# A change to a kernel

A Trainium2 kernel in raw Bass for eight cores. Each change is traced through the code before it is run; then its result is given, and at the end why.

## The inputs

From the reference program:

~~~python
D_MODEL = 1024
BATCH = 1
SEQ = 4096
DEPTH = 1
GRID_W = 64
CTX_LEN = 256
D_MIX = D_MODEL
D_A = D_MIX // 2
D_B = D_MIX - D_A
CHUNK = 128
SGU_GROUPS = 4
SGU_CH = D_A // SGU_GROUPS
NA_HEAD_DIM = 64
NA_HEADS = D_B // NA_HEAD_DIM
WIN_R = 8
WIN_C = 16
D_IN = 3 * D_A + 4 * D_B
BRANCH_WIDTHS = (D_A, D_A, D_A, D_B, D_B, D_B, D_B)
SPLIT_POINTS = tuple(int(s) for s in np.cumsum(BRANCH_WIDTHS)[:-1])
KV_START = 3 * D_A + D_B
KV_END = 3 * D_A + 3 * D_B
EPS = 1e-6
NEG_INF = -1e30
kernel_name = "hybrid_sgu_natten_prefix_block"
_drawn_inputs = setup_inputs
def setup_inputs(seed: int = 0) -> dict:
    key = jax.random.key(seed)
    ks = jax.random.split(key, 16)
    f32 = jnp.float32
    nrm = lambda k, shape: jax.random.normal(k, shape, dtype=f32)
    return {
        "x": nrm(ks[0], (BATCH, SEQ, D_MODEL)),
        "c": nrm(ks[1], (BATCH, D_MODEL)),
        "ctx": nrm(ks[2], (BATCH, CTX_LEN, D_MODEL)),
        "c_ctx": nrm(ks[3], (D_MODEL,)),
        "w_ada": nrm(ks[4], (DEPTH, D_MODEL, 3 * D_MODEL)) * (0.5 * D_MODEL ** -0.5),
        "b_ada": nrm(ks[5], (DEPTH, 3 * D_MODEL)) * 0.02,
        "norm_g": 1.0 + 0.02 * nrm(ks[6], (DEPTH, D_MODEL)),
        "w_in": nrm(ks[7], (DEPTH, D_MODEL, D_IN)) * D_MODEL ** -0.5,
        "sgu_norm_g": 1.0 + 0.02 * nrm(ks[8], (DEPTH, D_A)),
        "w_spatial": nrm(ks[9], (DEPTH, SGU_GROUPS, CHUNK, CHUNK)) * CHUNK ** -0.5,
        "b_spatial": nrm(ks[10], (DEPTH, SGU_GROUPS, CHUNK)) * 0.02,
        "q_norm_g": 1.0 + 0.02 * nrm(ks[11], (DEPTH, NA_HEAD_DIM)),
        "k_norm_g": 1.0 + 0.02 * nrm(ks[12], (DEPTH, NA_HEAD_DIM)),
        "rpb": nrm(ks[13], (DEPTH, NA_HEADS, 2 * WIN_R - 1, 2 * WIN_C - 1)) * 0.02,
        "w_out": nrm(ks[14], (DEPTH, D_MIX, D_MODEL)) * D_MIX ** -0.5,
    }
def setup_inputs(seed=0):
    import zlib
    import numpy as np
    out = dict(_drawn_inputs(seed))
    spreads = {}
    factors = {'ctx': 5.773,
     'b_ada': 6.379,
     'norm_g': 8.0,
     'sgu_norm_g': 8.0,
     'b_spatial': 8.0,
     'q_norm_g': 8.0,
     'k_norm_g': 8.0,
     'rpb': 8.0}
    for name, (base, spread) in spreads.items():
        noise = np.random.default_rng([zlib.crc32(name.encode()), seed]).standard_normal(out[name].shape)
        drawn = base * np.exp(spread * noise) if base else spread * noise
        out[name] = __import__('jax').numpy.asarray(drawn.astype(out[name].dtype))
    for name, factor in factors.items():
        out[name] = (out[name] * factor).astype(out[name].dtype)
    return out
~~~

## The kernel

This version passes the check below. Parts that the changes do not touch are left out, as marked.

~~~python
from contextlib import ExitStack
import numpy as np
import concourse.bass as bass
from concourse import mybir
F32 = mybir.dt.float32
F32R = mybir.dt.float32r
ACT = mybir.ActivationFunctionType
ALU = mybir.AluOpType
AX = mybir.AxisListType
CORES = 8
P = 128
D = 1024
KT = D // P
SEQ, CTX = 4096, 256
DA = 512
GROUPS = 4
H, DH = 8, 64
GW = 64
ROWS = SEQ // GW // CORES
OWN = ROWS * GW
OT = OWN // P
WR, WC = 8, 16
RPR, RPC = 2 * WR - 1, 2 * WC - 1
SLOTS = 2 * ROWS
LT = SLOTS * GW // P
TILES = LT + CTX // P
GR, HC = 4, 32
NG = OWN // P
KR, KC = GR + WR - 1, HC + WC // 2
LAT = KR * KC
KEYS = LAT + CTX
CR = 3
CHUNKS = [(r * KC, min(CR, KR - r) * KC) for r in range(0, KR, CR)] + [(LAT, P), (LAT + P, P)]
LC = len(CHUNKS) - 2
TR = KR + GR - 1
TPAD = HC - WC // 2
TW = RPC + 2 * TPAD + 1
ITEMS = NG * H
EPS = 1e-6
MASKED = 1e30
HIGHEST = 3.0e38
FIRST = OT
# ... lines 43 to 49 stand in the diff
SRING = 4
PARTS = ((0, 0), (0, 1), (1, 0))
V_STORES = 4
NKV, NIN, NW = 2 * KT, 7 * KT, 9 * KT
C_NORM, C_SHIFT, C_SCALE, C_GATE, C_COND, C_GQ, C_GK, NCOL = (*(i * KT for i in range(5)), 6 * KT, 6 * KT + 1, 6 * KT + 2)
SLOT_OF = [GR + 2 * i for i in range(OT)] + [0, 2, GR + ROWS, GR + ROWS + 2]
# ... lines 56 to 61 stand in the diff
B_SCORE = (2, 0)
# ... lines 63 to 68 stand in the diff
def k_bank(t):
    return FIRST_K[t] if t < FIRST else (7 if t % 2 else 5)
# ... lines 71 to 74 left out
    return late.index((t, job)) if (t, job) in late else t - 1 if job == "k" else None
def turn_bank(t):
    return B_TURN[(t + 1) % 3]
def build_program(nc):
# ... lines 79 to 85 left out
    wmod_d = inp("w_mod", [KT, P, 2 * D])
# ... lines 87 to 95 left out
    table_d = nc.dram_tensor("bias_tables", [NG, HC, H * TR, KC], F32, kind="Internal").ap()
    es = ExitStack()
    def sb(name, shape, dt=F32, stack=es):
        return stack.enter_context(nc.sbuf_tensor(name, shape, dt))
    def overlay(name, *stages):
        made, most = [], 0
        for stage in stages:
            with ExitStack() as here:
                made.append([sb(n, s, dt, here) for n, s, dt in stage])
            most = max(most, sum(int(np.prod(s[1:])) for _, s, _ in stage))
        sb(name, [P, most])
        return made
    def sem(name):
        return es.enter_context(nc.semaphore(name))
    ident = sb("ident", [P, P])
# ... lines 111 to 113 left out
    cond_tanh, pick = sb("cond_tanh", [P, 2 * KT]), sb("pick", [P, 2])
    gq = sb("gq_scaled", [P, 1])
    a_col, b_col = (sb(n, [P, 2, KT]) for n in ("a_col", "b_col"))
    minus_half, ones = sb("minus_half", [P, 16]), sb("ones", [P, 2])
# ... lines 118 to 121 left out
    bias, mask = [sb(f"bias{i}", [P, KEYS]) for i in range(BRING)], [sb(f"mask{i}", [P, LAT]) for i in range(2)]
    w_a = sb("w_a", [P, KT, 2, DA], F32R)
    raw = [sb(f"w_raw{i}", [P, DA]) for i in range(RAW)]
# ... lines 125 to 145 stand in the diff
        [("x_cols", [P, KT, P], F32), ("hf0", [P, GROUPS * P], F32), ("hf1", [P, GROUPS * P], F32)]
        + [(n, [P, KT, P], F32R) for n in ("s_hi0", "s_hi1", "s_lo0", "s_lo1")]
        + [("v_sb0", [P, DA], F32), ("v_sb1", [P, DA], F32)],
        [("spread_pad", [P, OT * DA], F32), ("gate_cond", [P, D], F32), ("gate_tanh", [P, D], F32),
         ("branch_pad", [P, 2 * OWN], F32), ("w_gate0", [P, D], F32), ("w_gate1", [P, D], F32)],
# ... lines 151 to 169 stand in the diff
    gate_cond_in = sem("gate_cond_in")
    x_in = [sem(f"x_in{i}") for i in range(2)]
    x_first_in = [sem(f"x_first_in{i}") for i in range(KT // 2)]
    wmod_in = [sem(f"w_mod_in{i}") for i in range(3)]
    raw_in = [sem(f"w_raw_in{i}") for i in range(RAW)]
# ... lines 175 to 178 left out
    bias_in = [sem(f"bias_in{i}") for i in range(BRING)]
# ... lines 180 to 183 left out
        sem(n) for n in ("consts_ready", "cond_tanhed", "cond_cleared", "cond_made", "picked", "pick_made"))
    mods_summed, mods_taken, mods_turned, cols_made = (
        sem(n) for n in ("mods_summed", "mods_taken", "mods_turned", "cols_made"))
# ... lines 187 to 195 stand in the diff
    squared, summed, meaned, rooted, qk_normed = (sem("qk_squared"), sem("qk_summed"), sem("qk_meaned"),
                                                  sem("qk_rooted"), sem("qk_normed"))
# ... lines 198 to 204 left out
    branch_used = sem("branch_used")
    ga_done, ga_tanhed, ga_silued, outa_made, outa_rounded = (
        sem("ga_done"), sem("ga_tanhed"), sem("ga_silued"), sem("outa_made"), sem("outa_rounded"))
    gate_tanhed, gate_cond_ready, gate_used, gate_summed, gate_spread, gate_made = (
        sem(n) for n in ("gate_tanhed", "gate_cond_ready", "gate_used", "gate_summed",
                         "gate_spread", "gate_made"))
# ... lines 211 to 226 left out
    def split_count(n):
# ... lines 228 to 234 stand in the diff
        ks = slice(4 * half, 4 * half + 4)
        return s_hi[t % 2][:, ks], s_lo[t % 2][:, ks]
    def three_products(bank, left, right, first, last):
        nc.tensor.matmul(bank, left[0], right[0], start=first, stop=False)
        nc.tensor.matmul(bank, left[0], right[1], start=False, stop=False)
        return nc.tensor.matmul(bank, left[1], right[0], start=False, stop=last)
    def key_places(t):
        at = SLOT_OF[t] * GW if t < LT else SLOTS * GW + (t - LT) * P
        hi, lo = (k_T[:, part, :, at:at + P] for part in range(2))
        return banks[:, turn_bank(t)].rearrange("p (h c) -> p h c", h=H // 2), hi, lo
    def query_piece(t, row):
        groups, at = slice(t // 2 * 2, t // 2 * 2 + 2), slice(2 * (t % 2) + row, P, GR)
        src = banks[:, TOK_BANKS[t]].rearrange("p (h r b c) -> p h r b c", h=H // 2, r=2, b=2)[:, :, row]
        return src, *(q[:, part, :, groups, at] for part in range(2))
    def group_tokens(ap, g):
        rg, half = divmod(g, 2)
        rows = ap[:, :, rg * GR * GW:(rg + 1) * GR * GW].rearrange("p a (r c) -> p a r c", c=GW)
        return rows[:, :, :, half * HC:(half + 1) * HC]
    with es, nc.Block() as block:
        @block.sync
        def _(sp):
            def load_x(t):
                if t >= FIRST + 2:
                    sp.wait_ge(x_squared, t - FIRST - 1)
                sp.dma_start(x_place(t)[:], x_d[t]).then_inc(x_arrived(t)[0], 16)
            def load_first(i):
                sp.dma_start(x_T[:, 2 * i:2 * i + 2].rearrange("p k c -> p (k c)"), x_first_d[i]
                             ).then_inc(x_first_in[i], 16)
            def load_columns(t):
                if t > FIRST:
                    sp.wait_ge(h_made, h_seq(t, 0))
# ... lines 266 to 273 stand in the diff
                sp.dma_start(raw[n % RAW][:], w_d[n]).then_inc(raw_in[n % RAW], 16)
            def store_v(t):
                sp.wait_ge(v_copied, t + 1)
                for half in range(2):
# ... lines 278 to 292 stand in the diff
            load_x(FIRST + 2)
# ... lines 294 to 296 left out
            for t in range(LATE, TILES):
# ... lines 298 to 303 left out
                if t - LATE < NG:
                    g = t - LATE
                    at = g // 2 * (H * TR * TW) + TPAD + WC - 1 - g % 2 * (WC // 2)
# ... lines 307 to 317 left out
            for b in range(2):
                sp.wait_ge(v_out[b], V_STORES * 16 * LT // 2)
            def load_gate(k):
                if k >= 2:
                    sp.wait_ge(gate_used, k - 1)
                sp.dma_start(w_gate[k % 2][:], wgate_d[k]).then_inc(wgate_in[k % 2], 16)
            def load_values(g, j):
                if g == 0 and j == 0:
# ... lines 326 to 332 stand in the diff
                rows = slice(GR * rg + CR * j, GR * rg + min(CR * (j + 1), KR))
                sp.dma_start(v_win[g % 2][j][0:CHUNKS[j][1], :], v_d[half, rows].rearrange("r c d -> (r c) d")
                             ).then_inc(vwin_in[g % 2][j], 16)
            def load_bias(t):
                if t >= BRING:
                    sp.wait_ge(added, t - BRING + 1)
                g, h = divmod(t, H)
                rows = bass.AP(table_d.tensor, (g * HC * H * TR + h * TR + GR - 1) * KC,
# ... lines 341 to 352 left out
            for n in range(NKV + KT, NIN):
# ... lines 354 to 356 left out
                if n == first_u:
                    sp.wait_ge(table_out, 16 * NG)
# ... lines 359 to 362 left out
                if n == first_u + BRING + 2:
                    load_mask(1)
                if n >= NIN - LC:
# ... lines 366 to 384 stand in the diff
            for n in range(NIN + KT + RAW, NW):
                load_w(n)
            for r in range(2 * OT):
                i, half = divmod(r, 2)
                sp.wait_ge(result_ready, r + 1)
# ... lines 390 to 394 left out
        def _(pool):
# ... lines 396 to 425 left out
            def split_w(n):
                pool.wait_ge(w_hi, n + 1)
                w = w_slot(n)
                nc.gpsimd.tensor_tensor(w[:, 1, :], raw[n % RAW][:], w[:, 0, :].bitcast(F32), ALU.subtract
                                        ).then_inc(w_split_pool, 1)
# ... lines 431 to 438 left out
            def mask_bias(t):
                g, b = t // H, t % BRING
                pool.wait_ge(bias_in[b], 16 * (t // BRING + 1))
# ... lines 442 to 455 stand in the diff
            def spread_rstd(t):
# ... lines 457 to 461 left out
            def tile_product(t, bank, weights, k):
                rows = slice(t * P, (t + 1) * P) if t < OT else slice(0, P)
# ... lines 464 to 466 left out
            def turn_heads(i, bank):
                pe.wait_ge(qk_normed, i + 1)
                for k in range(H // 2):
                    at = slice(k * P, (k + 1) * P)
                    last = nc.tensor.transpose(banks[:, bank, at], qkn[i % 2][:, at], ident[:])
                last.then_inc(turned, 1)
            def turn_keys(t):
# ... lines 474 to 478 left out
                    pe.wait_ge(turned_split, t - 2)
# ... lines 480 to 509 stand in the diff
            for t in range(FIRST):
                last = nc.tensor.transpose(banks[:, B_FIRST, t * P:(t + 1) * P],
# ... lines 512 to 530 stand in the diff
                pe.wait_ge(qk_normed, t - 1 if t >= FIRST + 2 else FIRST_K.index(k_bank(t)) + 1)
                for k in range(KT):
                    last = tile_product(t, k_bank(t), w_a, k)
# ... lines 534 to 609 left out
            def score(u):
                g, pair = divmod(u, PAIRS)
                rg, half = divmod(g, 2)
                if u:
                    pe.wait_ge(added, 2 * u)
                else:
                    pe.wait_ge(ua_gelued, GROUPS)
                    pe.wait_ge(turned_split, TILES + OT)
                    pe.wait_ge(gate_made, 1)
                latent = [k_T[:, part, pair, 0:SLOTS * GW].rearrange("p (r c) -> p r c", c=GW)[
                    :, GR * rg:GR * rg + KR, half * TPAD:half * TPAD + KC] for part in range(2)]
                context = [k_T[:, part, pair, SLOTS * GW:] for part in range(2)]
                for keys, first, size in ((latent, -LAT, LAT), (context, 0, CTX)):
                    for q_part, k_part in PARTS:
                        for parity in range(2):
                            rows = slice(parity * DH, (parity + 1) * DH)
                            at = B_SCORE[parity] * DA + DA + first
                            last = nc.tensor.matmul(bank_pairs[:, at:at + size], q[rows, q_part, pair, g, :],
                                                    keys[k_part][rows], start=(q_part + k_part == 0), stop=(q_part == 1))
                last.then_inc(scored, 1)
            def turn_probs(t):
                pe.wait_ge(exped, t + 1)
                if t == 0:
                    pe.wait_ge(ga_silued, 2)
                else:
                    pe.wait_ge(p_copied_a, t)
                    pe.wait_ge(p_copied_d, t)
                for j, (first, n) in enumerate(CHUNKS):
                    at = B_PT * DA + j * P
                    last = nc.tensor.transpose(bank_pairs[0:n, at:at + P], scores[t % SRING][:, first:first + n], ident[:])
                last.then_inc(p_turned, 1)
# ... lines 641 to 671 left out
            def out_products(i, half, second):
                rows = slice(i * P, (i + 1) * P)
# ... lines 674 to 685 left out
            def between_gates(step):
                if step == 2:
# ... lines 688 to 698 stand in the diff
                if u % PAIRS == 0:
                    turn_denominators(u // PAIRS - 1)
            turn_probs(ITEMS - 2)
            pe.wait_ge(added, ITEMS)
            pe.wait_ge(branch_used, 2 * GROUPS)
# ... lines 704 to 723 left out
        def _(act):
            def round_w(n):
                act.wait_ge(raw_in[n % RAW], 16 * (n // RAW + 1))
                if n >= NKV + KT:
                    before, k = divmod(n - NKV - KT, KT)
                    if k < KT - 1 or n >= NIN + KT:
                        act.wait_ge(w_used, (KT - 1) * before + k + 1)
                    else:
                        act.wait_ge((q_done, gb_done, va_done, ua_done, ga_done)[before], GROUPS)
                elif n >= NKV:
                    act.wait_ge(k_done, TILES)
                nc.scalar.activation(w_slot(n)[:, 0, :], raw[n % RAW][:], ACT.Copy).then_inc(w_hi, 1)
# ... lines 736 to 741 left out
            def take_mods(j):
# ... lines 743 to 758 stand in the diff
                act.wait_ge(cols_made, j + 1)
                nc.scalar.activation(act_hi[:, j, 0:FIRST * P], x_T[:, j], ACT.Identity, scale=a_col[:, 0, j:j + 1],
                                     bias=b_col[:, 0, j:j + 1]).then_inc(h_rounded, 1)
            def round_h(t, half):
# ... lines 763 to 766 left out
                for k in range(4):
                    j, at = 4 * half + k, slice(k * P, (k + 1) * P)
# ... lines 769 to 781 left out
            def copy_v(t):
# ... lines 783 to 785 left out
                nc.scalar.activation(v_sb[t % 2][:] if t < LT else v_ctx[:, t - LT, :], banks[:, v_bank(t)],
                                     ACT.Copy).then_inc(v_copied, 1)
            def round_keys(t):
                act.wait_ge(turned, t + 1)
                src, hi, _ = key_places(t)
                nc.scalar.activation(hi, src, ACT.Identity, scale=cols[:, C_GK:C_GK + 1]).then_inc(turned_hi, 1)
            def round_queries(t):
                act.wait_ge(turned, TILES + t + 1)
                for row in range(2):
# ... lines 795 to 813 stand in the diff
            square_heads(1)
# ... lines 815 to 889 left out
            def exp_item(t):
                act.wait_ge(added, t + 1)
                g, h = divmod(t, H)
                if g >= 2 and h == 0:
                    act.wait_ge(recip_ready, g - 1)
                s = t % SRING
                nc.scalar.activation(scores[s][:], scores[s][:], ACT.Exp, scale=-1.0,
                                     bias=least[:, s:s + 1], accum_out=den[:, g % 2, h:h + 1]
# ... lines 898 to 906 stand in the diff
                                     banks[0:rows, B_PT].rearrange("p (j c) -> p j c", j=LC), ACT.Copy
                                     ).then_inc(p_copied_a, 1)
            def tanh_gate(c):
                act.wait_ge(ga_done, c + 1)
                act.wait_ge(branch_used, c + 1)
                nc.scalar.activation(branch[c][:], banks[:, TOK_BANKS[c]], ACT.Tanh, scale=0.5
                                     ).then_inc(ga_tanhed, 1)
            def round_outa(c):
# ... lines 915 to 934 stand in the diff
                    nc.scalar.activation(group_tokens(act_hi[:, 4:8], g), group_tokens(sg_T[:], g), ACT.Copy
                                         ).then_inc(outb_rounded, 1)
            act.wait_ge(outb_made, NG)
# ... lines 938 to 942 left out
        def _(dve):
            def split_w(n):
                dve.wait_ge(w_hi, n + 1)
                w = w_slot(n)
                nc.vector.tensor_tensor(w[:, 1, :], raw[n % RAW][:], w[:, 0, :].bitcast(F32), ALU.subtract
                                        ).then_inc(w_split, 1)
# ... lines 949 to 991 left out
            def split_keys(t):
                src, hi, lo = key_places(t)
                dve.wait_ge(turned_hi, t + 1)
                nc.vector.scalar_tensor_tensor(
                    out=lo, in0=src, scalar=cols[:, C_GK:C_GK + 1], in1=hi.bitcast(F32),
                    op0=ALU.mult, op1=ALU.subtract).then_inc(turned_split, 1)
            def split_queries(t):
                dve.wait_ge(turned_hi, TILES + t + 1)
                for row in range(2):
                    src, hi, lo = query_piece(t, row)
                    for b in range(2):
                        last = nc.vector.scalar_tensor_tensor(
                            out=lo[:, :, b], in0=src[:, :, b], scalar=gq[:], in1=hi[:, :, b].bitcast(F32),
# ... lines 1005 to 1027 stand in the diff
                nc.vector.tensor_scalar(hf[j % 2][:], x_T[:, j], a_col[:, 0, j:j + 1], b_col[:, 0, j:j + 1],
                                        ALU.mult, ALU.add).then_inc(h_made, 1)
                dve.wait_ge(h_made, j + 1)
# ... lines 1031 to 1036 stand in the diff
            nc.vector.scalar_tensor_tensor(out=cond_st[:, :, 0:2].rearrange("p k c -> p c k"), in0=halves(cond_tanh[:]),
                                           scalar=1.0, in1=halves(cols[:, C_COND:C_COND + 2 * KT]), op0=ALU.add,
                                           op1=ALU.mult).then_inc(cond_made, 1)
# ... lines 1040 to 1043 left out
            nc.vector.tensor_scalar(pick[:], pick[:], 0.5, None, ALU.mult).then_inc(pick_made, 1)
            dve.wait_ge(cols_in, 16)
# ... lines 1046 to 1065 stand in the diff
            mean_x(FIRST)
            mean_x(FIRST + 1)
# ... lines 1068 to 1188 left out
            def add_bias(t):
                dve.wait_ge(scored, t // 2 + 1)
                dve.wait_ge(bias_ready, t + 1)
                if t == 0:
                    dve.wait_ge(bias_cleared, BRING)
                if t >= SRING:
                    dve.wait_ge(p_turned, t - SRING + 1)
                at, s = B_SCORE[t % 2] * DA + DA - LAT, t % SRING
                nc.vector.tensor_tensor_reduce(
                    out=scores[s][:], in0=bank_pairs[:, at:at + KEYS], in1=bias[t % BRING][:], scale=1.0,
                    scalar=HIGHEST, op0=ALU.add, op1=ALU.min, accum_out=least[:, s:s + 1]
# ... lines 1200 to 1208 stand in the diff
                                      ).then_inc(p_copied_d, 1)
            def silu_gate(c):
                dve.wait_ge(ga_tanhed, c + 1)
                nc.vector.scalar_tensor_tensor(out=branch[c][:], in0=branch[c][:], scalar=1.0,
                                               in1=banks[:, TOK_BANKS[c]], op0=ALU.add, op1=ALU.mult
                                               ).then_inc(ga_silued, 1)
            def split_outa(c):
# ... lines 1216 to 1231 stand in the diff
                    dve.wait_ge(recip_turned, g)
# ... lines 1233 to 1243 left out
            def gate_outputs(g):
# ... lines 1245 to 1247 left out
                nc.vector.tensor_tensor(out, by_group(B_O[g % 2]), out, ALU.mult).then_inc(outb_made, 1)
            def split_outputs(g):
                dve.wait_ge(outb_rounded, g + 1)
# ... lines 1251 to 1264 stand in the diff
                    gate_outputs(t // H - 1)
# ... lines 1266 to 1273 left out
            for r in range(2 * OT):
                i, half = divmod(r, 2)
                at = slice(half * DA, (half + 1) * DA)
# ... lines 1277 to 1289 left out
    rows = SEQ // GW
# ... lines 1291 to 1317 left out
    both = lambda v: np.tile(f(v)[0], 2)[:, None]
# ... lines 1319 to 1322 left out
    w_mod = f(w_ada)[0][:, :2 * D].reshape(KT, P, 2, KT, P).transpose(3, 1, 0, 2, 4).reshape(KT, P, 2 * D)
# ... lines 1324 to 1327 left out
    weights = np.concatenate([np.stack([k_b, v_b], axis=1).reshape(2 * KT, P, DA), q_b, g_b, v_a, u_a, g_a, out])
# ... lines 1329 to 1336 left out
    for core in range(CORES):
        slots = [SLOT_OF[t] + r for t in range(LT) for r in range(2)]
        tiles = x2[[grid_row(core, s) for s in slots]].reshape(LT, P, D)
        rows = np.concatenate([tiles, ctx2])
# ... lines 1341 to 1352 left out
~~~

## The check

Each version is built for the chip and then run in the instruction-level simulator with its race detector on. The run must end, and the outputs must be finite and agree with the reference within bounds. A version can fail by a data race, a semaphore race, a deadlock, NaN or inf, wrong values, a read of memory that it has not written, or a refusal by the build. The simulator fills memory that was never written with NaN and refuses most reads of bytes that still belong to an earlier tile.

## Change 1, to the kernel above

~~~diff
--- before.py
+++ after.py
@@ -43,7 +43,7 @@
 LATE = FIRST - 1
 RAW = 4
 EARLY_SUMS = 2
-LATE_WEIGHTS = 7
+RAMP = 6
 BRING = 4
 PAIRS = 8 // 2
 PRING = 4
@@ -56,6 +56,7 @@
 B_MOD, QUADS = 4, 4
 B_SUMS, B_FIRST = (0, 1, 2, 3), 5
 B_RSTD = 4
+WARM_UP, WARM_ON = 36, 8
 B_TURN = (1, 2, 3)
 FIRST_K, FIRST_V = (7, 5, 0, 1), (6, 2, 3)
 COL_BANKS, TOK_BANKS = (0, 1, 2, 3), (4, 5, 6, 7)
@@ -63,6 +64,8 @@
 B_PT, B_O = 4, (6, 7)
 B_OUT = ((2, 3), (0, 1), (4, 5), (6, 7))
 HALF = KT // 2
+GROUPED = ((0,), (1,), (2, 3), (4, 5), (6, 7))
+SUM_AT = {0: 1, 1: 1, 3: 0, 5: 0}
 STEPS = [[(k, c) for c in range(4)] for k in range(HALF)] + [[(k, c) for k in range(HALF, KT)] for c in range(4)]
 QUERY_TURNS = {0: (0, 1), 1: (2,), 3: (3,)}
 POOL_SPLITS = range(NKV + 2 * KT, NKV + 3 * KT)
@@ -125,21 +128,22 @@
     act_hi, act_lo = sb("act_hi", [P, KT, OWN], F32R), sb("act_lo", [P, KT, OWN], F32R)
     v_ctx = sb("v_ctx", [P, CTX // P, DA])
     gate_bc = sb("gate_bc", [P, D])
-    (*w_mod, x_T), (k_T,) = overlay(
-        "at_keys", [(f"w_mod{i}", [P, KT, 2 * P], F32) for i in range(3)] + [("x_T", [P, KT, FIRST * P], F32)],
+    (w_mod, x_T), (k_T,) = overlay(
+        "at_keys", [("mod_blocks", [P, 3, KT, 2 * P], F32), ("x_T", [P, KT, FIRST * P], F32)],
         [("k_T", [P, 2, H // 2, SLOTS * GW + CTX], F32R)])
-    (w_b,), (q, *more_scores), out_bufs = overlay(
+    (w_b,), (q, *more), out_bufs = overlay(
         "at_queries", [("w_b", [P, KT, 2, DA], F32R)],
-        [("q", [P, 2, H // 2, NG, P], F32R)] + [(f"scores{i}", [P, KEYS], F32) for i in range(2, SRING)],
+        [("q", [P, 2, H // 2, NG, P], F32R)] + [(f"scores{i}", [P, KEYS], F32) for i in range(2, SRING)]
+        + [(f"p_T{i}", [P, len(CHUNKS), P], F32) for i in range(2)],
         [(f"x_res{i}", [P, D], F32) for i in range(OT)] + [(f"result{i}", [P, DA], F32) for i in range(4)])
     x_res, result = out_bufs[:OT], out_bufs[OT:]
     x_t, (sg_T,) = overlay("at_silu", [(f"x_t{i}", [P, D], F32) for i in range(2)],
                            [("silu_gT", [P, GROUPS, OWN], F32)])
     (cond_st, *mod_part), (qkn0, qkn1, _, squares), at_scores = overlay(
-        "at_scores", [("cond_st", [P, KT, P // QUADS], F32)] + [(f"mod_part{i}", [P, 2 * P], F32) for i in range(2)],
+        "at_scores", [("cond_st", [P, KT, P // QUADS], F32)] + [(f"mod_part{i}", [P, 4 * P], F32) for i in range(2)],
         [("qkn0", [P, DA], F32), ("qkn1", [P, DA], F32), ("context_pad", [P, D], F32), ("squares", [P, DA], F32)],
         [(f"scores{i}", [P, KEYS], F32) for i in range(2)])
-    qkn, scores = (qkn0, qkn1), (*at_scores, *more_scores)
+    qkn, scores = (qkn0, qkn1), (*at_scores, *more[:2])
     (_, squares_T, rstd_bc), streaming, spreading, gating, attending = overlay(
         "at_stream",
         [("first_pad", [P, 2 * D], F32), ("squares_T", [P, KT, FIRST * P], F32), ("rstd_bc", [P, FIRST * P], F32)],
@@ -151,19 +155,18 @@
         [("v_gate", [P, OT, DA], F32), ("mixed", [P, GROUPS, OWN], F32)]
         + [(f"branch{c}", [P, OWN], F32) for c in range(GROUPS)],
         [(f"v_win{i}", [P, DA], F32) for i in range(LC)]
-        + [("p_T0", [P, len(CHUNKS), P], F32), ("p_T1", [P, len(CHUNKS), P], F32)]
         + [(f"v_win{LC + i}", [P, DA], F32) for i in range(LC)]
-        + [("stream_pad", [P, DA], F32), ("rden", [P, DA], F32)])
+        + [("stream_pad", [P, GROUPS * OWN], F32), ("rden", [P, DA], F32)])
     x_cols, hf0, hf1, s_hi0, s_hi1, s_lo0, s_lo1, v_sb0, v_sb1 = streaming
     hf, s_hi, s_lo, v_sb = (hf0, hf1), (s_hi0, s_hi1), (s_lo0, s_lo1), (v_sb0, v_sb1)
     gate_cond, gate_tanh, w_gate = spreading[1], spreading[2], spreading[4:6]
     v_gate, mixed, branch = gating[0], gating[1], gating[2:]
-    p_T, v_win, rden = attending[LC:LC + 2], (attending[:LC], attending[LC + 2:LC + 2 + LC]), attending[-1]
+    v_win, rden = (attending[:LC], attending[LC:2 * LC]), attending[-1]
     (junk,), (ws_T, bs_bc, sgu_bc), late_p_T = overlay(
         "at_spatial", [("junk", [P, D], F32)],
         [("ws_T", [P, GROUPS, P], F32), ("bs_bc", [P, GROUPS, P], F32), ("sgu_bc", [P, DA], F32)],
         [(f"p_T{i}", [P, len(CHUNKS), P], F32) for i in (2, 3)])
-    p_T = (*late_p_T, *p_T)
+    p_T = (*late_p_T, *more[2:])
     banks = es.enter_context(nc.psum_tensor("banks", [P, 8, DA], F32))
     bank_pairs = banks[:].rearrange("p b c -> p (b c)")
     cols_in, spatial_in = sem("cols_in"), sem("spatial_in")
@@ -187,9 +190,8 @@
     w_hi, w_split, w_split_pool, w_used = sem("w_hi"), sem("w_split"), sem("w_split_pool"), sem("w_used")
     x_squared, x_meaned, x_rooted = sem("x_squared"), sem("x_meaned"), sem("x_rooted")
     columns_in, rstd_spread = sem("x_columns_in"), sem("x_rstd_spread")
-    ones_ready, even_squared, odd_squared, pair_added, first_summed, first_meaned, first_rooted = (
-        sem(n) for n in ("ones_ready", "even_squared", "odd_squared", "pair_added", "first_summed", "first_meaned",
-                         "first_rooted"))
+    ones_ready, first_squared, first_added, first_summed, first_meaned, first_rooted = (
+        sem(n) for n in ("ones_ready", "first_squared", "first_added", "first_summed", "first_meaned", "first_rooted"))
     first_spread, first_taken, x_scaled = sem("first_spread"), sem("first_taken"), sem("x_scaled")
     h_made, h_rounded, h_split = sem("h_made"), sem("h_rounded"), sem("h_split")
     k_done, v_done, q_done = sem("k_done"), sem("v_done"), sem("q_done")
@@ -228,7 +230,12 @@
         if n in POOL_SPLITS:
             return w_split_pool, n - POOL_SPLITS.start + 1
         return w_split, n + 1 - (len(POOL_SPLITS) if n >= POOL_SPLITS.stop else 0)
-    mod_places = banks[:, B_MOD, 2 * P:2 * P + 2], banks[:, B_MOD, 2 * P + 2:2 * P + 4]
+    def group_of(j):
+        return next(i for i, group in enumerate(GROUPED) if j in group)
+    def mod_places(j):
+        at = 4 * GROUPED[group_of(j)].index(j)
+        return banks[:, B_MOD, at:at + 2], banks[:, B_MOD, at + 2:at + 4]
+    late_splits = {RAMP + 2 + 2 * k: NIN + RAW + k for k in range(2 * HALF)}
     def h_seq(t, half):
         return KT + 2 * (t - FIRST) + half
     def h_parts(t, half):
@@ -266,8 +273,8 @@
                 sp.dma_start(x_cols[:], x_cols_d[t - FIRST]).then_inc(columns_in, 16)
             def load_mod(j):
                 if j >= 3:
-                    sp.wait_ge(mods_summed, j - 2)
-                sp.dma_start(w_mod[j % 3][:].rearrange("p k c -> p (k c)"), wmod_d[j]).then_inc(wmod_in[j % 3], 16)
+                    sp.wait_ge(mods_summed, group_of(j - 3) + 1)
+                sp.dma_start(w_mod[:, j % 3].rearrange("p k c -> p (k c)"), wmod_d[j]).then_inc(wmod_in[j % 3], 16)
             def load_w(n):
                 if n >= RAW:
                     sp.wait_ge(*split_count(n - RAW))
@@ -278,15 +285,24 @@
                     for r in range(2):
                         at = r * GW + half * TPAD
                         sp.dma_start(v_d[half, SLOT_OF[t] + r], v_sb[t % 2][at:at + KC, :]).then_inc(v_out[t % 2], 16)
+            for i in range(2):
+                load_first(i)
             sp.dma_start(cols[:], cols_d).then_inc(cols_in, 16)
-            for i in range(KT // 2):
+            for i in range(2, KT // 2):
                 load_first(i)
             load_mod(0)
-            for j in range(KT):
-                load_w(2 * j)
-                load_w(2 * j + 1)
-                if j + 1 < KT:
-                    load_mod(j + 1)
+            for n in range(2):
+                load_w(n)
+            load_mod(1)
+            for n in range(2, 4):
+                load_w(n)
+            load_mod(2)
+            for j in range(3, KT):
+                load_mod(j)
+                load_w(2 * j - 2)
+                load_w(2 * j - 1)
+            for n in range(2 * KT - 2, 2 * KT):
+                load_w(n)
             load_x(FIRST)
             load_columns(FIRST)
             load_x(FIRST + 1)
@@ -326,7 +342,6 @@
                     sp.wait_ge(mix_done, OT)
                 elif g == 1 and j == 0:
                     sp.wait_ge(outa_made, GROUPS)
-                    sp.wait_ge(branch_used, 2 * GROUPS)
                 elif g >= 2:
                     sp.wait_ge(summed_v, PAIRS * (g - 1))
                 rg, half = divmod(g, 2)
@@ -366,19 +381,16 @@
                     load_values(0, n - NIN + LC)
             for n in range(NIN, NIN + BRING):
                 load_w(n)
+            late_loads = {t + BRING + 1: n for t, n in late_splits.items()}
             for t in range(BRING, ITEMS):
                 g, h = divmod(t, H)
                 load_bias(t)
-                if t >= BRING + 2 and t < BRING + 2 + HALF:
-                    load_w(NIN + HALF + t - BRING - 2)
-                if g == 1 and h >= LC:
-                    load_values(1, h - LC)
-                if g >= 2 and h < LC:
+                if t in late_loads:
+                    load_w(late_loads[t])
+                if g and h < LC:
                     load_values(g, h)
                 if h == 2 and 1 < g + 1 < NG:
                     load_mask(g + 1)
-                if 2 * H + LC <= t < 2 * H + LC + RAW:
-                    load_w(NIN + KT + t - 2 * H - LC)
             sp.wait_ge(scored, ITEMS // 2)
             for i in range(OT):
                 sp.dma_start(x_res[i][:], x_d[i]).then_inc(xres_in, 16)
@@ -442,14 +454,20 @@
                 pool.wait_ge(mask_in[g % 2], 16 * (g // 2 + 1))
                 nc.gpsimd.tensor_tensor(bias[b][:, 0:LAT], mask[g % 2][:], bias[b][:, 0:LAT],
                                         ALU.subtract).then_inc(bias_ready, 1)
-            for t in range(BRING):
-                mask_bias(t)
-            for c in range(GROUPS):
+            def mix_gate(c):
                 pool.wait_ge(ga_silued, c + 1)
                 pool.wait_ge(branch_used, GROUPS)
                 nc.gpsimd.tensor_tensor(branch[c][:], branch[c][:], mixed[:, c, :], ALU.mult
                                         ).then_inc(outa_made, 1)
-            for t in range(BRING, ITEMS):
+            for t in range(BRING):
+                mask_bias(t)
+            mix_gate(0)
+            mask_bias(BRING)
+            mask_bias(BRING + 1)
+            for c in range(1, GROUPS):
+                mix_gate(c)
+                mask_bias(BRING + 1 + c)
+            for t in range(BRING + 1 + GROUPS, ITEMS):
                 mask_bias(t)
         @block.tensor
         def _(pe):
@@ -480,30 +498,40 @@
                 turn_heads(t, turn_bank(t))
             pe.wait_ge(ident_ready, 1)
             pe.wait_ge(ones_ready, 1)
-            for i in range(KT // 2):
-                pe.wait_ge(pair_added, i + 1)
-                for t in range(FIRST):
-                    last = nc.tensor.matmul(banks[:, B_SUMS[t], 0:2], squares_T[:, 2 * i, t * P:(t + 1) * P],
-                                            ones[:], start=(i == 0), stop=(i == KT // 2 - 1))
+            def warm(count):
+                for _ in range(count):
+                    nc.tensor.matmul(banks[:, FIRST_K[0], 0:P], ident[:], ident[:], start=True, stop=True)
+            warm(WARM_UP)
+            pe.wait_ge(first_added, KT - 1)
+            for t in range(FIRST):
+                last = nc.tensor.matmul(banks[:, B_SUMS[t], 0:2], squares_T[:, 0, t * P:(t + 1) * P], ones[:],
+                                        start=True, stop=True)
             last.then_inc(first_summed, 1)
-            def sum_mods(j):
-                if j == 0:
+            def sum_mods(i):
+                group = GROUPED[i]
+                if i == 0:
                     pe.wait_ge(cond_made, 1)
                 else:
-                    pe.wait_ge(cols_made, j)
-                pe.wait_ge(wmod_in[j % 3], 16 * (j // 3 + 1))
+                    pe.wait_ge(cols_made, group[0])
+                for j in group:
+                    pe.wait_ge(wmod_in[j % 3], 16 * (j // 3 + 1))
+                places = sorted(j % 3 for j in group)
+                slots = slice(places[0], places[-1] + 1, max(places[-1] - places[0], 1))
                 for k in range(KT):
                     rows = slice(k % QUADS * (P // QUADS), (k % QUADS + 1) * (P // QUADS))
-                    last = nc.tensor.matmul(banks[rows, B_MOD, 0:2 * P], cond_st[:, k, :], w_mod[j % 3][:, k, :],
-                                            start=(k < QUADS), stop=(k >= KT - QUADS))
+                    last = nc.tensor.matmul(banks[rows, B_MOD, 0:2 * P * len(group)], cond_st[:, k, :],
+                                            w_mod[:, slots, k, :], start=(k < QUADS), stop=(k >= KT - QUADS))
                 last.then_inc(mods_summed, 1)
-            def turn_mods(j):
-                if j == 0:
+            def turn_mods(i):
+                if i == 0:
                     pe.wait_ge(pick_made, 1)
-                pe.wait_ge(mods_taken, j + 1)
-                for s in range(2):
-                    last = nc.tensor.matmul(mod_places[s], mod_part[j % 2][:, s * P:(s + 1) * P], pick[:],
-                                            start=True, stop=True)
+                pe.wait_ge(mods_taken, i + 1)
+                places = sorted(j % 3 for j in GROUPED[i])
+                for j in GROUPED[i]:
+                    for s in range(2):
+                        at = (2 * places.index(j % 3) + s) * P
+                        last = nc.tensor.matmul(mod_places(j)[s], mod_part[i % 2][:, at:at + P], pick[:],
+                                                start=True, stop=True)
                 last.then_inc(mods_turned, 1)
             sum_mods(0)
             pe.wait_ge(first_rooted, 1)
@@ -512,19 +540,20 @@
                                            x_rstd[:, t:t + 1].to_broadcast([P, P]), ident[:])
             last.then_inc(first_spread, 1)
             turn_mods(0)
+            warm(WARM_ON)
             for j in range(KT):
                 pe.wait_ge(h_split, j + 1)
                 for weights, first_banks, done in ((w_a, FIRST_K, k_done), (w_b, FIRST_V, v_done)):
                     pe.wait_ge(w_split, 2 * j + 1 + int(weights is w_b))
                     for t, bank in enumerate(first_banks):
+                        if weights is w_a and j in SUM_AT:
+                            if t == SUM_AT[j]:
+                                sum_mods(group_of(j + 1))
+                            if t == SUM_AT[j] + 2:
+                                turn_mods(group_of(j + 1))
                         last = tile_product(t, bank, weights, j)
                         if j == KT - 1:
                             last.then_inc(done, 1)
-                        if j + 1 < KT and weights is w_a:
-                            if t == 1:
-                                sum_mods(j + 1)
-                            if t == FIRST - 1:
-                                turn_mods(j + 1)
                     if j == KT - 1 and weights is w_a:
                         spread_rstd(FIRST)
             def keys(t):
@@ -688,11 +717,18 @@
                     spread_gate()
                 if step == 3:
                     score(0)
+                if step == HALF:
+                    score(1)
+                if step == HALF + 2:
+                    turn_probs(0)
+                    score(2)
             block_of_products(NKV + 4 * KT, TOK_BANKS, False, lambda c: pe.wait_ge(mix_biased, c + 1), ga_done,
                               between_gates)
             for u in range(1, ITEMS // 2):
-                score(u)
-                turn_probs(2 * u - 2)
+                if u > 2:
+                    score(u)
+                if u > 1:
+                    turn_probs(2 * u - 2)
                 if u >= 2:
                     sum_values(u - 2)
                 turn_probs(2 * u - 1)
@@ -743,16 +779,16 @@
                 act.wait_ge(mods_summed, j + 1)
                 if j >= 2:
                     act.wait_ge(mods_turned, j - 1)
-                nc.scalar.activation(mod_part[j % 2][:], banks[:, B_MOD, 0:2 * P], ACT.Copy).then_inc(mods_taken, 1)
+                part = slice(0, 2 * P * len(GROUPED[j]))
+                nc.scalar.activation(mod_part[j % 2][:, part], banks[:, B_MOD, part], ACT.Copy).then_inc(mods_taken, 1)
             def tanh_cond():
                 act.wait_ge(cols_in, 16)
                 nc.scalar.activation(cond_tanh[:], cols[:, C_COND:C_COND + 2 * KT], ACT.Tanh, scale=0.5
                                      ).then_inc(cond_tanhed, 1)
-            def square_even(i):
-                act.wait_ge(x_first_in[i], 16)
-                nc.scalar.activation(squares_T[:, 2 * i], x_T[:, 2 * i], ACT.Square).then_inc(even_squared, 1)
+            def square_first(j):
+                act.wait_ge(x_first_in[j // 2], 16)
+                nc.scalar.activation(squares_T[:, j], x_T[:, j], ACT.Square).then_inc(first_squared, 1)
             def take_first():
-                act.wait_ge(first_spread, 1)
                 nc.scalar.activation(rstd_bc[:], banks[:, B_FIRST], ACT.Copy).then_inc(first_taken, 1)
             def round_first_h(j):
                 act.wait_ge(x_scaled, j + 1)
@@ -795,19 +831,22 @@
                     src, hi, _ = query_piece(t, row)
                     last = nc.scalar.activation(hi, src, ACT.Identity, scale=gq[:])
                 last.then_inc(turned_hi, 1)
+            for j in range(HALF):
+                square_first(j)
             tanh_cond()
-            for i in range(KT // 2):
-                square_even(i)
+            for j in range(HALF, KT):
+                square_first(j)
             take_mods(0)
             round_w(0)
-            take_first()
             for j in range(KT):
                 if j:
                     round_w(2 * j)
                 round_first_h(j)
+                if j == 0:
+                    take_first()
                 round_w(2 * j + 1)
-                if j + 1 < KT:
-                    take_mods(j + 1)
+                if j in SUM_AT:
+                    take_mods(group_of(j + 1))
             square_x(FIRST)
             square_x(FIRST + 1)
             square_heads(0)
@@ -898,9 +937,7 @@
                                      ).then_inc(exped, 1)
             def copy_probs(t):
                 act.wait_ge(p_turned, t + 1)
-                if 2 <= t < PRING:
-                    act.wait_ge(outa_made, t)
-                elif t >= PRING:
+                if t >= PRING:
                     act.wait_ge(summed_v, (t - PRING) // 2 + 1)
                 rows = CHUNKS[0][1]
                 nc.scalar.activation(p_T[t % PRING][0:rows, 0:LC, :],
@@ -915,20 +952,29 @@
                 act.wait_ge(outa_made, c + 1)
                 act.wait_ge(ga_done, GROUPS)
                 nc.scalar.activation(act_hi[:, c, :], branch[c][:], ACT.Copy).then_inc(outa_rounded, 1)
-            for k in range(HALF):
-                round_w(n + k)
             for t in range(2):
                 exp_item(t)
-            for c in range(GROUPS):
+            tanh_gate(0)
+            for t in range(2, 4):
+                exp_item(t)
+            for c in range(1, 3):
                 tanh_gate(c)
-            for t in range(2, ITEMS + 2):
+            copy_probs(0)
+            exp_item(4)
+            tanh_gate(3)
+            copy_probs(1)
+            exp_item(5)
+            for t in range(2, RAMP - 2):
+                copy_probs(t)
+            for t in range(RAMP, ITEMS + 2):
                 copy_probs(t - 2)
                 if t < ITEMS:
                     exp_item(t)
-                if t - 2 < GROUPS:
-                    round_outa(t - 2)
-                if 0 <= t - LATE_WEIGHTS < HALF:
-                    round_w(NIN + HALF + t - LATE_WEIGHTS)
+                c, odd = divmod(t - RAMP, 2)
+                if c < GROUPS and not odd:
+                    round_outa(c)
+                if c < 2 * HALF and odd:
+                    round_w(NIN + c)
                 if t >= H + 5 and t % H == 5:
                     g = t // H - 1
                     act.wait_ge(outb_made, g + 1)
@@ -1005,23 +1051,24 @@
                             op0=ALU.mult, op1=ALU.subtract)
                 last.then_inc(turned_split, 1)
             def make_cols(j):
-                dve.wait_ge(mods_turned, j + 1)
-                shift, scale = mod_places
+                dve.wait_ge(mods_turned, group_of(j) + 1)
+                shift, scale = mod_places(j)
                 nc.vector.tensor_scalar(b_col[:, :, j], shift, cols[:, C_SHIFT + j:C_SHIFT + j + 1], None, ALU.add)
                 nc.vector.tensor_scalar(a_col[:, :, j], scale, scale1[:, j:j + 1],
                                         cols[:, C_NORM + j:C_NORM + j + 1], ALU.add, ALU.mult).then_inc(cols_made, 1)
-            def add_squares(i):
-                dve.wait_ge(x_first_in[i], 16)
-                nc.vector.tensor_tensor(squares_T[:, 2 * i + 1], x_T[:, 2 * i + 1], x_T[:, 2 * i + 1], ALU.mult
-                                        ).then_inc(odd_squared, 1)
-                dve.wait_ge(even_squared, i + 1)
-                dve.wait_ge(odd_squared, i + 1)
-                nc.vector.tensor_tensor(squares_T[:, 2 * i], squares_T[:, 2 * i], squares_T[:, 2 * i + 1], ALU.add
-                                        ).then_inc(pair_added, 1)
+            def add_squares(j):
+                if j > 1:
+                    dve.wait_ge(first_added, j - 1)
+                dve.wait_ge(first_squared, j + 1)
+                nc.vector.tensor_tensor(squares_T[:, 0], squares_T[:, 0], squares_T[:, j], ALU.add).then_inc(first_added, 1)
             def scale_x(j):
                 if j == 0:
+                    dve.wait_ge(first_spread, 1)
+                    rows = banks[:, B_FIRST]
+                else:
                     dve.wait_ge(first_taken, 1)
-                nc.vector.tensor_tensor(x_T[:, j], x_T[:, j], rstd_bc[:], ALU.mult).then_inc(x_scaled, 1)
+                    rows = rstd_bc[:]
+                nc.vector.tensor_tensor(x_T[:, j], x_T[:, j], rows, ALU.mult).then_inc(x_scaled, 1)
             def make_first_h(j):
                 dve.wait_ge(x_scaled, j + 1)
                 dve.wait_ge(cols_made, j + 1)
@@ -1031,6 +1078,8 @@
                 dve.wait_ge(h_rounded, j + 1)
                 nc.vector.tensor_tensor(act_lo[:, j, 0:FIRST * P], hf[j % 2][:], act_hi[:, j, 0:FIRST * P].bitcast(F32),
                                         ALU.subtract).then_inc(h_split, 1)
+            for j in range(1, HALF):
+                add_squares(j)
             dve.wait_ge(cond_tanhed, 1)
             dve.wait_ge(cond_cleared, 1)
             halves = lambda ap: ap.rearrange("p (c k) -> p c k", c=2)
@@ -1046,20 +1095,22 @@
             nc.vector.tensor_scalar(scale1[:], cols[:, C_SCALE:C_SCALE + KT], 1.0, None, ALU.add)
             nc.vector.tensor_scalar(gq[:], cols[:, C_GQ:C_GQ + 1], -DH ** -0.5, None, ALU.mult
                                     ).then_inc(consts_ready, 1)
-            for i in range(KT // 2):
-                add_squares(i)
+            for j in range(HALF, KT):
+                add_squares(j)
             dve.wait_ge(first_summed, 1)
             nc.vector.tensor_scalar(x_meansq[:, 0:FIRST], banks[:, B_SUMS[0]:B_SUMS[-1] + 1, 0], 1.0 / D, EPS, ALU.mult, ALU.add
                                     ).then_inc(first_meaned, 1)
+            split_w(0)
             dve.wait_ge(consts_ready, 1)
-            make_cols(0)
-            split_w(0)
             scale_x(0)
             for j in range(KT):
                 if j:
                     split_w(2 * j)
+                if j in (0, 1) or j % 2 == 0:
                     make_cols(j)
                 make_first_h(j)
+                if j > 1 and j % 2 == 0:
+                    make_cols(j + 1)
                 split_w(2 * j + 1)
                 if j + 1 < KT:
                     scale_x(j + 1)
@@ -1200,9 +1251,7 @@
                 ).then_inc(added, 1)
             def copy_probs(t):
                 dve.wait_ge(p_turned, t + 1)
-                if 2 <= t < PRING:
-                    dve.wait_ge(outa_made, t)
-                elif t >= PRING:
+                if t >= PRING:
                     dve.wait_ge(summed_v, (t - PRING) // 2 + 1)
                 nc.vector.tensor_copy(p_T[t % PRING][:, LC:, :],
                                       banks[:, B_PT + 1, 0:CTX].rearrange("p (j c) -> p j c", j=2)
@@ -1216,16 +1265,20 @@
                 dve.wait_ge(outa_rounded, c + 1)
                 nc.vector.tensor_tensor(act_lo[:, c, :], branch[c][:], act_hi[:, c, :].bitcast(F32), ALU.subtract
                                         ).then_inc(branch_used, 1)
-            for k in range(HALF):
-                split_w(n + k)
             for t in range(2):
                 add_bias(t)
-            for c in range(GROUPS):
+            silu_gate(0)
+            for t in range(2, 4):
+                add_bias(t)
+            for c in range(1, 3):
                 silu_gate(c)
-            for t in range(2, 2 + GROUPS):
-                add_bias(t)
-                copy_probs(t - 2)
-                split_outa(t - 2)
+            copy_probs(0)
+            add_bias(4)
+            copy_probs(1)
+            add_bias(5)
+            silu_gate(3)
+            for t in range(2, RAMP - 2):
+                copy_probs(t)
             def invert(g):
                 dve.wait_ge(exped, H * (g + 1))
                 if g:
@@ -1251,14 +1304,17 @@
                 nc.vector.tensor_tensor(group_tokens(act_lo[:, 4:8], g), group_tokens(sg_T[:], g),
                                         group_tokens(act_hi[:, 4:8], g).bitcast(F32), ALU.subtract
                                         ).then_inc(outb_split, 1)
-            for t in range(2 + GROUPS, ITEMS + 2):
+            for t in range(RAMP, ITEMS + 2):
                 if t < ITEMS:
                     add_bias(t)
                 if t % H == 0:
                     invert(t // H - 1)
                 copy_probs(t - 2)
-                if 1 <= t - LATE_WEIGHTS <= HALF:
-                    split_w(NIN + HALF + t - LATE_WEIGHTS - 1)
+                c, odd = divmod(t - RAMP - 1, 2)
+                if 0 <= c < GROUPS and not odd:
+                    split_outa(c)
+                if t - RAMP >= 2 and c < 2 * HALF and odd:
+                    split_w(NIN + c)
                 if t >= H + 2 and t % H == 2:
                     scale_gate(t // H - 1)
                 if t >= H + 4 and t % H == 4:
~~~

### Trace

1. Inventory in diff order.
   - Constants: `RAMP`, `WARM_UP`, `WARM_ON`, `GROUPED`, `SUM_AT`, `late_splits`.
   - Overlays: `w_mod` becomes one `[P,3,KT,2P]` block, `mod_part` doubles, and two `p_T` buffers move to `at_queries`.
   - Semaphores: `first_squared` and `first_added` replace the even, odd and pair trio.
   - SP: the order of `load_first`, `load_mod`, `load_w`, values and late weights changes.
   - Pool: `mix_gate` is interleaved with `mask_bias`.
   - PE: warm matmuls on bank 7, one sum of squares, grouped mods in bank 4, an earlier `score(1)`, `turn_probs(0)` and `score(2)`.
   - ACT: all the squares, `take_first` moved behind `round_first_h(0)`, new ramp order.
   - DVE: accumulation into `squares_T[:, 0]`, `scale_x(0)` reading bank 5 directly, new ramp order.

2. Squares. ACT increments `first_squared` per j. DVE j=1 waits for 2, so squares 0 and 1 exist. j=2 waits `first_added` 1 and `first_squared` 3; j=7 waits 6 and 8. Adds 1..7 give 7 increments, and PE waits `KT - 1` = 7. The chain is complete. DVE stops at `cond_tanhed` after j=3, and ACT issues the tanh after square 3, so no cycle forms.

3. Grouped mods. Group (2,3) has places [0,2], so `slots` is 0:3:2; (4,5) gives 1:3:1 and (6,7) gives 0:2:1. The output is 512 fp32 columns, exactly one bank. `mod_part` takes 4P = 512 columns. In `turn_mods`, `places.index(j % 3)` maps j=3 to the first half and j=2 to the second, matching the moving order. Places are columns 0..3 and 4..7, written after `mods_taken`. Nothing accumulates there, so repeated `start=True` only clears bits. The next sum waits `cols_made >= group[0]`: 1, 2, 4, 6, thus every reader of the earlier group is finished.

4. Do the mod loads deadlock? mod 3 needs sum 1. w4, w5 need splits 0 and 1. mod 4 needs sum 2, issued at j=0, t=1. mod 5 waits `group_of(2)+1` = 3, issued at j=1 and needing mods 2 and 3, both earlier on SP. Sum 4 at j=3 needs mods 4 and 5; ahead of mod 5 are w6, w7, which need splits 2 and 3 from j=1. mod 7 needs sum 4; sum 5 at j=5 needs mod 7, behind w10, w11 that need splits 6 and 7 from j=3. Progress holds. DVE runs `make_cols(3)` at j=2, before PE's wait for 4.

5. Bank 5 in the opening. PE writes `banks[:, B_FIRST]` with `B_FIRST` = 5 and increments `first_spread`. DVE's `scale_x(0)` waits for that and reads bank 5. Could ACT's `take_first`, which lost its own `first_spread` wait, read too early or collide with DVE? ACT first passes `round_first_h(0)`, which waits `x_scaled >= 1`, the completion of `scale_x(0)`. These two readers are ordered.

6. When does PE next write bank 5? `FIRST_K = (7, 5, 0, 1)`, so the key product t=1 at j=0 opens bank 5. Its visible waits are `h_split >= 1`, `w_split >= 1`, and, from `sum_mods(1)` at t=1, `cols_made >= 1` plus `wmod_in[1] >= 16`.
   - `h_split` 1: `make_first_h(0)` on DVE waits `h_rounded >= 1`, which `round_first_h(0)` increments. `take_first` is issued behind it on ACT.
   - `w_split` 1: DVE's `split_w(0)` follows `round_w(0)`, also ahead of `take_first`.
   - `cols_made` 1: `make_cols(0)` depends on `mods_turned` 1 only.
   - `wmod_in`: a DMA that has no link to ACT's copy.

   So none of these waits implies `first_taken`.

7. Does something else close it? `first_taken` is awaited by `scale_x(1)`, which DVE issues after `h_split` 1 and after `split_w(1)`. PE meets a consequence of it at j=1, or at the w_b pass through `w_split >= 2` not even then, since `split_w(1)` precedes `scale_x(1)`. `turn_mods(1)` waits `mods_taken >= 2`, which follows `take_first` on ACT, but it stands at t=3, after the bank 5 matmul. In the old order `take_first` came before `round_first_h(0)` and `scale_x` waited for `first_taken`, so `h_split` 1 carried the edge. The move removed it. The inside of `tile_product` is partly left out; no line printed puts a wait there.

8. Timing. After `h_rounded` 1, ACT copies 512 columns from PSUM while DVE subtracts 512 columns. The copy may well finish first, but that is duration and not order. PE could overwrite the reciprocal rows that `rstd_bc` takes for every later `scale_x(j)`, and the Trainium skill's page "PSUM — Partial Sum Buffer" says a TensorE write and a ScalarE read of one bank and quadrant together are a collision. The pair write PE and read ACT, same bytes, has no path of increments and waits.

9. Warm matmuls. Bank 7, PE only, with `ident_ready` already awaited; the product at t=0, j=0 starts that bank afresh. Nothing else there.

10. Space and aliasing. KEYS = 440+256 = 696. `at_queries` is 4096 + 1392 + 1536 = 7024 floats, below w_b's 8192. In the attending stage eight `v_win` cover 0..4095, which is `v_gate` and `mixed`; the pad covers `branch`, and `rden` stays at 6144. `load_values(1, 0)` still waits `outa_made` 4, the last read of `mixed`, so dropping `branch_used` is sound.

11. The attention ramp. `score(1)` at step 4 waits `added` 2, supplied by DVE's first two adds. `turn_probs(0)` at step 6 waits `ga_silued` 2, freeing banks 4 and 5; DVE reaches `silu_gate(1)` after adds 2 and 3, which `score(1)` feeds. Pool masks 4 and 5 after `mix_gate(0)`, then 6, 7, 8, then from 9: no gap. `copy_probs(0)` follows `silu_gate(2)`, which needs c=2 done, and PE does not wait for that copy before finishing the gate products. How `sum_values` guards banks 6 and 7 is left out.

12. Weighing. The unordered PE write to bank 5 at j=0, t=1 against ACT's `take_first` is present on every schedule and is met in the opening. No deadlock, shape or space fault precedes it. The forecast is that the race detector reports the data race on PSUM bank 5; the reservation is the unseen body of `tile_product`, and a detector that might judge by timing.

Verdict before the run: it fails with a data race (chance of passing: 13 in 100).

### Result

The version failed with a data race.

~~~text
PsumBankConflict: PSUM bank conflict (core 0): PE WRITE(banks) and the earlier Activation READ(banks) both use PSUM bank 5, partitions 0-31, and nothing orders them: the earlier instruction is Activation instruction #13 and engine PE is only synchronized with Activation instructions through #12.
Prior Instruction I-2952 : ACT Activation out=[dt.float32@rstd_bc_set:[[512, 128], [1, 512]]] in=[dt.float32@banks_set+2560:[[4096, 128], [1, 512]], 0, 1, 0] func=ActivationFunctionType.Copy  update:S[first_taken]++1
Current Instruction I-703 :  PE Matmult out=[dt.float32@banks_set+2560:[[4096, 128], [1, 512]]] in=[dt.float32r@w_a_set:[[8192, 128], [1, 512]], dt.float32r@act_hi_set+128:[[4096, 128], [1, 128]]] start_tensor_calc=True stop_tensor_calc=False tile_size=(128, 128) tile_position=(0, 0) 
~~~

## Trying a fix

Steps 6 and 7 found this fault: Activation #13 is `take_first`, reading bank 5 into `rstd_bc`; the PE write is the j=0, t=1 key product. PE is ordered only through #12. A `first_taken` wait before that product supplies the missing edge and keeps `take_first` in its new place.

~~~diff
--- before.py
+++ after.py
@@ -547,4 +547,6 @@
                     pe.wait_ge(w_split, 2 * j + 1 + int(weights is w_b))
                     for t, bank in enumerate(first_banks):
+                        if j == 0 and bank == B_FIRST:
+                            pe.wait_ge(first_taken, 1)
                         if weights is w_a and j in SUM_AT:
                             if t == SUM_AT[j]:
~~~

Bank 5 occurs only in `FIRST_K`, so PE waits once, directly ahead of the write. `take_first` needs `x_scaled` 1 and `cols_made` 1, which rest on `first_spread` and `turn_mods(0)`, both issued by PE before the loop, so no cycle forms. DVE's read of bank 5 is already ordered by `h_split` 1. The remaining risk is a second fault in the reordered attention ramp, whose guards are partly left out. Chance of passing: 77 in 100.

The patched version passed the check.

The run confirms the missing edge: with the wait the detector reports nothing; the patched version was not run on a chip. The patch cures the fault. "Directly ahead of the write" is false: the wait stands ahead of `sum_mods(1)`, which PE issues at the same t before the product, so the bank 4 sums are held behind ACT's copy too, although they do not need it. Placed just before `tile_product`, the wait would order the same write. "Bank 5 occurs only in `FIRST_K`" is false: `TOK_BANKS` and `k_bank` name it too; the loop's other tuple, `FIRST_V`, does not. Issuing `take_first` ahead of `round_first_h(0)`, with its `first_spread` wait, would order the PE write again, but would leave ACT's read of bank 5 unordered against DVE's `scale_x(0)`, which now reads that bank too; one of the two would have to wait for the other.

## Why change 1 failed

The rule, from the detector's message and the PSUM page, is that two engines' accesses to one bank in the same 32-partition quadrant need an order. In the passing kernel `take_first()` ran before `round_first_h(0)`, and `scale_x` waited for `first_taken`, so PE's `h_split` wait carried it. The page measures a PE write over a ScalarE read as an error with wrong data, so on a chip `rstd_bc` could take wrong values if the two meet.

The trace in hindsight. Steps 6 and 7 decided it.

Step 6 has one false clause, "`make_cols(0)` depends on `mods_turned` 1 only". DVE issues it behind `split_w(0)`, the `consts_ready` wait and `scale_x(0)` too. None of these follows `take_first`, so the finding stands.

Step 7 is also wrong that `w_split >= 2` at the w_b pass carries nothing. `split_w(1)` waits `w_hi` 2, which comes from `round_w(1)`, and ACT issues that behind `take_first`. So this wait does order the copy, but only after the bank 5 product, and the finding stands.

Step 8's "may well finish first" was a guess about durations. Step 7 left open the body of `tile_product`; the result settles that it holds no wait that orders the copy. The patched version's pass shows that the simulator found no fault in the spaces, mod loads and ramp of steps 4, 10 and 11.

To carry over. When a PSUM read is moved later on its engine's queue, check that the next write of that bank by another engine comes after a wait, direct or through other engines, that rests on the read or on a later compute instruction or drain on the read's queue, since a wait that used to imply it may now stop one instruction short.
